# A change to a kernel

A Trainium2 kernel in Tile. Each change is traced through the code before it is run; then its result is given, and at the end why.

## The inputs

From the reference program:

~~~python
D_MODEL = 1024
BATCH = 1
SEQ = 256
DEPTH = 2
CTX_LEN = 256
GRID_W = 64
NORM_EPS = 1e-6
GDN_HEADS = 8
GDN_HEAD_DIM = 128
GDN_WIDTH = GDN_HEADS * GDN_HEAD_DIM
GDN_CHUNK = 64
QKV_CONV = 5
CMLP_GROUPS = 4
CMLP_CHUNK = 128
CMLP_WIDTH = 512
CMLP_GROUP_DIM = CMLP_WIDTH // CMLP_GROUPS
POOL_WINDOWS = (2, 4, 8, 16)
POOL_GROUPS = 4
POOL_WIDTH = 512
POOL_GROUP_DIM = POOL_WIDTH // POOL_GROUPS
N_BRANCH = 3
IN_SIZES = (GDN_WIDTH, GDN_WIDTH, GDN_WIDTH, GDN_WIDTH, 2 * GDN_HEADS, 2 * GDN_HEADS,
            CMLP_WIDTH, CMLP_WIDTH, POOL_WIDTH, N_BRANCH * D_MODEL)
IN_COLS = sum(IN_SIZES)
N_EXPERTS = 16
EXPERT_FF = 1024
EC_CAPACITY = 2
kernel_name = 'hybrid_gdn_cmlp_pool_ecmoe_dit'
~~~

The reference program's inputs, by name, type and shape:

~~~text
x: float32 [1, 256, 1024]
c: float32 [1, 1024]
ctx: float32 [1, 256, 1024]
c_ctx: float32 [1024]
w_ada: float32 [2, 1024, 6144]
b_ada: float32 [2, 6144]
norm1_w: float32 [2, 1024]
norm2_w: float32 [2, 1024]
w_in: float32 [2, 1024, 8736]
qkv_conv_w: float32 [2, 5, 3072]
gdn_a_log: float32 [2, 2, 8]
gdn_dt_bias: float32 [2, 2, 8]
gdn_norm_w: float32 [2, 128]
cmlp_ln_w: float32 [2, 512]
cmlp_ln_b: float32 [2, 512]
cmlp_w_s: float32 [2, 4, 128, 128]
cmlp_b_s: float32 [2, 4, 128]
pool_w: float32 [2, 4, 128, 128]
pool_scale: float32 [2, 512]
w_br_a: float32 [2, 1024, 1024]
w_br_b: float32 [2, 512, 1024]
w_br_c: float32 [2, 512, 1024]
w_out: float32 [2, 1024, 1024]
w_router: float32 [2, 1024, 16]
w_gate: float32 [2, 16, 1024, 1024]
w_up: float32 [2, 16, 1024, 1024]
w_down: float32 [2, 16, 1024, 1024]
final_norm_w: float32 [1024]
~~~

## The kernel

This version passes the check below. Parts that the changes do not touch are left out, as marked.

~~~python
import numpy as np
import concourse.bass as bass
from concourse import mybir
F32 = mybir.dt.float32
F32R = mybir.dt.float32r
U32 = mybir.dt.uint32
I32 = mybir.dt.int32
AF = mybir.ActivationFunctionType
ALU = mybir.AluOpType
AX = mybir.AxisListType
PSUM = bass.MemoryType.PSUM
DRAM = bass.MemoryType.DRAM
D = 1024
EPS = 1e-6
NH = 8
WINDOWS = (2, 4, 8, 16)
NE = 16
CAP = 32
BIG = 1e30
COL_Q, COL_K, COL_V, COL_Z = 0, 1024, 2048, 3072
COL_AB = 4096
COL_U, COL_VG, COL_P = 4128, 4640, 5152
COL_G = 5664
LEVELS = (1, 2, 4, 8, 16)
C_ID, C_ONE, C_CUM, C_NB, C_NM, C_IC, C_PX, C_IOTA, C_PCOL = 0, 128, 256, 512, 768, 1088, 1120, 1632, 1888
C_LEN = 1890
# ... lines 27 to 51 left out
        same = (r // (2 * b)) == (q // (2 * b))
# ... lines 53 to 62 left out
def _col_tiles(w):
    l, k, c = w.shape
    t = w.reshape(l, k // 512, 4, 128, c // 256, 256).transpose(0, 4, 1, 3, 2, 5)
    return np.ascontiguousarray(t).reshape(l, c // 256, k // 512, 128, 1024)
def _in_tiles(w):
    l = w.shape[0]
    ab = w[:, :, COL_AB:COL_AB + 32].reshape(l, 8, 128, 32).transpose(0, 2, 1, 3)
    return _col_tiles(np.concatenate([w[:, :, :COL_AB], w[:, :, COL_AB + 32:]], axis=2)), np.ascontiguousarray(ab)
def _ada_tiles(w):
    l = w.shape[0]
    t = w.reshape(l, 8, 128, 3, 2, 1024).transpose(0, 3, 4, 1, 2, 5)
    first = w[:, :, 0:2048].reshape(l, 8, 128, 2, 2, 512).transpose(0, 4, 1, 2, 3, 5).reshape(l, 2, 8, 128, 1024)
    return np.ascontiguousarray(np.concatenate([first[:, None], t[:, 1:]], axis=1))
def _expert_tiles(w):
    l, e = w.shape[:2]
    return np.ascontiguousarray(w.reshape(l, e, 4, 2, 128, D).transpose(0, 1, 2, 4, 3, 5)).reshape(l, e, 4, 128, 2 * D)
# ... lines 79 to 108 left out
PAGE = 2048
PAGES = 25
UNIT = 32
class Tl:
    def __init__(s, prog, shape, dt, space, name, lim):
        s.prog, s.shape, s.dt, s.space, s.name, s.lim = prog, list(shape), dt, space, name, lim
        n = 1
        for d in shape[1:]:
            n *= d
        s.n = n
        s.size = -(-n // UNIT) * UNIT
        s.addr, s.alive, s.left, s.first, s.last = None, False, 0, None, None
        s.writes, s.reads, s.pe = [], [], None
# ... lines 122 to 137 left out
class Page:
    def __init__(s, i, dt, cls=None):
        s.i, s.dt, s.cls, s.tile = i, dt, cls, None
    def real(s, prog):
        if s.tile is None:
            s.tile = prog.pool.tile([128, PAGE], s.dt, tag=f"page{s.i}", bufs=1, name=f"page{s.i}")
        return s.tile
class View:
    def __init__(s, tile, chain=()):
        s.tile, s.chain = tile, chain
    def __getitem__(s, i):
        return View(s.tile, s.chain + ((0, i),))
    def rearrange(s, pat, /, **kw):
        return View(s.tile, s.chain + ((1, pat, kw),))
    def bitcast(s, dt):
        return View(s.tile, s.chain + ((2, dt),))
    def to_broadcast(s, sh):
        return View(s.tile, s.chain + ((3, sh),))
    def rows(s, off, dims):
        return View(s.tile, s.chain + ((4, off, dims),))
    def ap(s, addr):
# ... lines 159 to 171 left out
    def real(s):
        return s.ap(s.tile.addr)
# ... lines 174 to 176 left out
    def __init__(s, prog, eng):
        s.prog, s.eng = prog, eng
    def __getattr__(s, fn):
        return lambda *a, **k: s.prog.record(s.eng, fn, a, k)
# ... lines 181 to 197 left out
class Prog:
    def __init__(s, nc, pool, banks, limits):
        s.nc, s.pool, s.banks = nc, pool, banks
        s.probe = Page(0, F32).real(s)
        s.ops, s.bias, s.gate, s.win, s.limits = [], 0, 0, limits["window"], limits
        s.tensor, s.vector, s.scalar, s.gpsimd = (Eng(s, (e,)) for e in ("pe", "dve", "act", "pool"))
        s.sync = Eng(s, ("dma",))
        s.ad = Eng(s, ("act", "dve"))
        s.av = Eng(s, ("act", "dve"))
    def tile(s, shape, dt=F32, name="", lim=None):
        return View(Tl(s, shape, dt, "sbuf", name, lim))
    def bank(s, name="", lim="ps"):
        return View(Tl(s, [128, 512], F32, "psum", name, lim))
    def dram(s, ap, name=""):
        t = Tl(s, list(ap.shape), F32, "dram", name, None)
        t.addr = ap
        return View(t)
# ... lines 215 to 218 left out
        op.succ, op.tiles, op.deps = [], {}, set()
# ... lines 220 to 269 left out
        def free(ap):
            n = 1
            for d in tuple(ap.shape)[1:]:
                n *= d
            return n
        def views():
            for v in list(op.a) + list(op.k.values()):
                if not isinstance(v, View) and hasattr(v, "shape") and hasattr(v, "ap"):
                    yield v
# ... lines 279 to 307 left out
    def order(s):
# ... lines 309 to 311 left out
        N = len(ops)
# ... lines 313 to 321 left out
        use = lambda t: ([("ps", 1)] if t.space == "psum" else [("sb", t.size)]) + (
            [(t.lim, 1)] if t.lim in s.limits else [])
        tiles = []
# ... lines 325 to 404 left out
        def release(t):
            t.alive = False
            for r, z in use(t):
                prof[r][front[0]:t.last + 1] -= z
            give(t, t.addr)
# ... lines 410 to 421 left out
        same = {"pe": 0.0, "act": 155.0, "dve": 130.0, "pool": 105.0, "dma": 1000.0}
# ... lines 423 to 427 left out
        def backlog(o, x):
            return sum(ops[y[1]].cost[o] for y in ready[o] if y < x and len(ops[y[1]].eng) == 1 and not started[y[1]])
# ... lines 430 to 539 left out
    def emit(s, out):
        eng = {"pe": s.nc.tensor, "act": s.nc.scalar, "dve": s.nc.vector, "pool": s.nc.gpsimd, "dma": s.nc.sync}
        r = lambda v: v.real() if isinstance(v, View) else v
        for op in out:
            a, k, fn = [r(v) for v in op.a], {n: r(v) for n, v in op.k.items()}, op.fn
            if fn == "copy":
                fn = "tensor_copy"
                if op.on == "act":
                    a, fn = a + [AF.Copy], "activation"
            if fn == "scale":
                if op.on == "act":
                    fn, a, k = "activation", a[:2] + [AF.Copy], dict(scale=a[2])
                else:
                    fn, a, k = "tensor_scalar", a + [None], dict(op0=ALU.mult)
            if fn == "affine":
                if op.on == "act":
                    fn, a, k = "activation", a[:2] + [AF.Identity], dict(scale=a[2], bias=a[3])
                else:
                    fn, k = "tensor_scalar", dict(op0=ALU.mult, op1=ALU.add)
            op.inst = getattr(eng[op.on], fn)(*a, **k)
ROOMY = 8
CREDIT, REFILL, START = 320.0, 256 / 3700.0, 250.0
XAT = (3, 7)
CALLS = (-3, -1)
EAT = 8
EARLY = 2
FIRST = -600
SPLIT = (0, 0)
LAST = (1, 0)
GATE = 3
LATE = 300
ORDER = ((), (0,1), (2,3), ())
FILL = (1,)
TURNS = ("bsbspbsbsbpbpbpb", "sspssp")
ROOM = dict(w=0, wa=0)
EVERY = (0.7, 1.0)
NY = 1
WIN = (2000, 1200, 5000)
class Mix:
    def __init__(s, l, k, full):
        s.l, s.k, s.full = l, k, full
        s.off, s.qoff = 256 * k, 256 * k if l == 0 else 0
        s.ya = [None] * 4
class Net:
    def __init__(s, tc, t, out, dbg=None):
        s.tc, s.t, s.out = tc, t, out
    def act(s, out, in_, func, **kw):
        s.nc.scalar.activation(out, in_, func, **kw)
    def tt(s, out, a, b, op, eng=None):
        (eng or s.nc.vector).tensor_tensor(out, a, b, op=op)
    def mm(s, out, lhsT, rhs, start, stop, chk=True):
        s.nc.tensor.matmul(out, lhsT, rhs, start=start, stop=stop, skip_group_check=not chk)
    def bc_rows(s, ap, off, dims):
        if isinstance(ap, View):
            return ap.rows(off, dims)
        return bass.AP(tensor=ap.tensor, offset=ap.offset + off, ap=[[0, 128]] + dims)
    def mod_rows(s, l, k, c):
        return s.modd[l][c // 2].rows((64 * (c % 2) + k) * 512, [[32 * 512, 2], [1, 512]])
    def bank(s, name):
        return s.p.bank(name)
    def rsqrt(s, out, x, shape):
        V = s.nc.vector
        y = s.p.tile([128] + shape, F32, name="rq")
        p = s.p.tile([128] + shape, F32, name="rq")
        V.tensor_scalar(out.bitcast(I32), x.bitcast(I32), -0.5, float(0x5f3759df), op0=ALU.mult, op1=ALU.add)
        for _ in range(2):
            s.tt(y, out, out, ALU.mult)
            s.tt(y, y, x, ALU.mult)
            V.tensor_scalar(p, y, 0.375, -1.25, op0=ALU.mult, op1=ALU.add)
            s.tt(p, p, y, ALU.mult)
            V.scalar_tensor_tensor(out, p, 1.875, out, op0=ALU.add, op1=ALU.mult)
    def rms_scale(s, out, ss):
        v = s.p.tile([128, 2], F32, name="rm")
        s.nc.vector.tensor_scalar(v, ss, 1.0 / D, EPS, op0=ALU.mult, op1=ALU.add)
        s.rsqrt(out, v, [2])
    def run(s):
        tc, t = s.tc, s.t
        limits = dict(w=3, hi=4, wa=4, wi=16, we=18, fill=0.94, window=800, spare=0, clock=4096 / 1.2, share=0.5, room=ROOM)
        with tc.tile_pool(name="sb", bufs=1) as sb, tc.tile_pool(name="ps", bufs=1, space=PSUM) as ps, \
                tc.tile_pool(name="dram", bufs=1, space=DRAM) as dp, tc.manual_schedule():
            banks = [ps.tile([128, 512], F32, name=f"bank{i}") for i in range(8)]
            s.p = s.nc = Prog(tc.nc, sb, banks, limits)
            s.modd = [[s.p.dram(dp.tile([128, 512], F32, name=f"mod{l}{g}")) for g in range(3)] for l in range(2)]
            s.rowsd = [[s.p.dram(dp.tile([48, 256], F32, name=f"rows{l}{k}")) for k in range(2)] for l in range(2)]
            s.record()
            s.p.emit(s.p.order())
    def record(s):
        nc, t, p = s.nc, s.t, s.p
        craw = p.tile([128, 8, 2], F32, name="craw")
        nc.sync.dma_start(craw, t["cs"])
        s.cst = p.tile([128, C_LEN], F32, name="cst")
        nc.sync.dma_start(s.cst[:, 0:C_CUM], t["cst"][:, 0:C_CUM])
        c = s.cst
        s.ident = c[:, C_ID:C_ID + 128]
# ... lines 634 to 639 left out
        s.iota = c[:, C_IOTA:C_IOTA + 256]
        s.pcol = c[:, C_PCOL:C_PCOL + 2]
        s.cs32 = p.tile([128, 8, 32], F32, name="cs32")
        nc.vector.memset(s.cs32, 0.0)
        cth = p.tile([128, 8, 2], F32, name="cth")
        s.act(cth, craw, AF.Tanh, scale=0.5)
        nc.vector.tensor_scalar(cth, cth, 0.5, 0.5, op0=ALU.mult, op1=ALU.add)
        s.tt(s.cs32[:, :, 0:2], cth, craw, ALU.mult)
        s.sel4 = p.tile([4, 4, 32], F32, name="sel4")
        nc.vector.tensor_copy(s.sel4, s.ident[0:4, 0:4, None].to_broadcast([4, 4, 32]))
        s.xs = [None, None]
        s.rows = [t["ctx"], t["x"]]
        s.xin = [p.tile([128, 2, D], F32, name="xin") for _ in range(2)]
        s.small = {}
        for n, sh in (("n1", [128, 2, 8]), ("conv", [128, 2, 24, 5]), ("psc", [128, 2, 4]), ("wr", [128, 2, 8, 16]),
                      ("alog", [128, 2, 16]), ("dtb", [128, 2, 16]), ("gnw", [128, 2])):
            s.small[n] = p.tile(sh, F32, name="sm_" + n)
        nc.sync.dma_start(s.small["n1"], t["n1"])
        s.A1 = p.tile([128, 2, 2, 8], F32, name="A1")
        s.B1 = p.tile([128, 2, 2, 8], F32, name="B1")
        s.later, s.calls, s.halves, s.shT, s.shw = [], 0, 0, {}, {}
        s.selA = p.tile([128, 2, 2], F32, name="selA")
        i4 = s.ident.rearrange("p (h a r) -> p h a r", h=2, a=2)
        s.tt(s.selA, i4[:, 0, :, 0:2], i4[:, 1, :, 0:2], ALU.add)
        for n, _ in enumerate(s.ada_in(0)):
            if n == EAT:
                s.mark = len(p.ops)
            if n in XAT:
                k = XAT.index(n)
                nc.sync.dma_start(s.xin[k], s.rows[k].rearrange("(t p) d -> p t d", p=128))
        p.bias = LATE
        nc.sync.dma_start(s.cst[:, C_CUM:C_LEN], t["cst"][:, C_CUM:C_LEN])
        for n in ("conv", "psc", "wr", "gnw"):
            nc.sync.dma_start(s.small[n], t[n])
        for n, w in (("alog", 16), ("dtb", 16)):
            nc.sync.dma_start(s.small[n], s.bc_rows(t[n], 0, [[w, 2], [1, w]]))
        p.bias = 0
        s.wr = p.tile([128, 2, 8, 32], F32, name="wr32")
        nc.gpsimd.memset(s.wr, 0.0)
        nc.vector.tensor_copy(s.wr[:, :, :, 0:16], s.small["wr"])
        nc.vector.tensor_scalar(s.small["gnw"], s.small["gnw"], 0.5, None, op0=ALU.mult)
        for l in range(2):
            s.layer(l)
    def pump(s, every):
        s.calls += every
        while s.later and s.calls >= 1:
            s.calls -= 1
            win, s.p.win = s.p.win, 10 ** 9
            if next(s.later[0], None) is None:
                s.later.pop(0)
            s.p.win = win
    def flush(s):
        while s.later:
            s.pump(1)
    def layer(s, l):
# ... lines 695 to 697 left out
        ms = (c, x)
        p.win = WIN[0]
        s.hh = [p.tile([128, 2, 512], F32R, name="hh") for _ in range(4)]
        s.hl = [p.tile([128, 2, 512], F32R, name="hl") for _ in range(4)]
        if l == 0:
            hs = [s.norm_T(m, *s.norm(m)) for m in ms]
        else:
            ns = [s.norm(m) for m in ms]
            hs = [s.norm_T(m, *a) for m, a in zip(ms, ns)]
        for m, h32 in zip(ms, hs):
            s.start(m, h32)
        s.later.append(s.ada(l, ((1, (0, 1)), (2, (0,) if LAST[l] else (0, 1)))))
        if l == 0:
            s.later.append(s.ada_in(1))
        s.every, s.calls = EVERY[l], CALLS[l]
        s.gdn(l, ms, s.side(l, ms))
        s.flush()
        r = s.moe_start(l, (0, 1) if l == 0 else (1,))
# ... lines 716 to 727 left out
    def ada(s, l, parts):
        nc, t = s.nc, s.t
        for g, halves in parts:
            ps = s.bank("ada")
            js = [j for a in halves for j in (2 * a, 2 * a + 1)]
            for k2 in range(4):
                ws = {}
                for kt in (2 * k2, 2 * k2 + 1):
                    for a in halves:
                        w = s.p.tile([128, 2, 512], F32, name="wada", lim="wa")
                        nc.sync.dma_start(w.rearrange("p a b -> p (a b)"), t["w_ada"][l, g, a, kt])
                        ws[kt, a] = w
                if k2 == 0:
                    b = s.p.tile([4, 512], F32, name="bada")
                    nc.sync.dma_start(b, t["b_ada"][l, g * 2048:g * 2048 + 2048].rearrange("(j c) -> j c", j=4))
                    for j in js:
                        s.mm(ps[32 * j:32 * j + 32, :], s.sel4[:, j, :], b, True, False)
                for kt in (2 * k2, 2 * k2 + 1):
                    for j in js:
                        s.mm(ps[32 * j:32 * j + 32, :], s.cs32[:, kt, :], ws[kt, j // 2][:, j % 2, :], False, kt == 7)
                yield 1
                yield 1
            mr = s.p.tile([128, 512], F32, name="mr")
            r = slice(32 * js[0], 32 * js[-1] + 32)
            s.p.av.copy(mr[r, :], ps[r, :])
            nc.sync.dma_start(s.modd[l][g][r, :], mr[r, :])
            if g == 1:
                s.shift(l, mr)
    def shift(s, l, mr):
# ... lines 757 to 761 left out
        s.shT[l] = s.p.tile([128, 2, 8], F32, name="shT")
# ... lines 763 to 768 left out
        part = s.p.tile([128, 2], F32, name="shp")
# ... lines 770 to 773 left out
        s.shw[l] = s.p.tile([128, 2, 16], F32, name="shw")
        nc.vector.tensor_copy(s.shw[l], out[:, 0:64].rearrange("p (r e) -> p r e", r=2)[:, :, 0:16])
    def ada_in(s, l):
        nc, t = s.nc, s.t
        for hf in range(2):
            ps = s.bank("ada")
            for kt in range(8):
                w = s.p.tile([128, 2, 512], F32, name="wada", lim="wi" if l == 0 else "wa")
                nc.sync.dma_start(w.rearrange("p a b -> p (a b)"), t["w_ada"][l, 0, hf, kt])
                if kt == 0:
                    b = s.p.tile([2, 512], F32, name="bada")
# ... lines 785 to 791 left out
            mr = s.p.tile([128, 512], F32, name="mr")
# ... lines 793 to 802 left out
    def wsplit(s, src):
# ... lines 804 to 808 left out
        w = s.p.tile([128, 4, 256], F32, name="w", lim="w")
        nc.sync.dma_start(w.rearrange("p k c -> p (k c)"), src)
        hl = s.p.tile([128, 2, 4, 256], F32R, name="hl", lim="hi")
# ... lines 812 to 817 left out
        s.p.bias = 0
        return hi, lo
    def block(s, x, kt):
        return x[kt] if len(x[0].tile.shape) == 2 else x[kt // 2][:, kt % 2, :]
    def proj(s, src, rng, xh=None, xl=None):
# ... lines 823 to 833 left out
        for u in range(n // 256):
            ps = s.bank("pj")
            v, bl = (ps[:, None, :], (u,)) if n == 512 else (ps.rearrange("p (b c) -> p b c", b=2), (0, 1))
            ops = [(b, 4 * kh + k, k, a, wt, xt) for kh, a in order for b in bl for k in range(4)
                   for wt, xt in ((w[kh][0], xh), (w[kh][0], xl), (w[kh][1], xh))]
            for z, (b, kt, k, a, wt, xt) in enumerate(ops):
                s.mm(v[:, b - bl[0], a[0]:a[1]], wt[:, k, 128 * b:128 * b + 128],
                     s.block(xt, kt)[:, rng.start + a[0]:rng.start + a[1]], z == 0, z == len(ops) - 1, chk=False)
            units.append((v, slice(bl[0], bl[-1] + 1)))
        return units
    def proj_tok(s, src, offs, xh=None, xl=None):
# ... lines 845 to 848 left out
        for o in offs:
            v = s.bank("pj").rearrange("p (b c) -> p b c", b=2)
            ops = [(i, 4 * kh + k, k, wt, xt) for kh, (hi, lo) in enumerate(w) for i in range(2) for k in range(4)
                   for wt, xt in ((hi, xh), (hi, xl), (lo, xh))]
            for z, (i, kt, k, wt, xt) in enumerate(ops):
                s.mm(v[:, i, :], xt[kt // 2][:, kt % 2, o + 128 * i:o + 128 * i + 128], wt[:, k, :], z == 0,
                     z == len(ops) - 1, chk=False)
            out.append(v)
        return out
    def start(s, m, h32):
        m.cl = s.p.tile([128, 2, 8, 16], F32, name="cl")
        s.decays(m.l, m.k, h32, m.cl)
    def gdn(s, l, ms, side):
        p = s.p
        Y, X = [], []
        for r in range(NY):
            Y.append(p.tile([128, 2, 8, 128], F32, name="Y"))
            s.nc.gpsimd.memset(Y[r], 0.0)
            X.append(p.tile([128, 2, 8, 32], F32, name="X64"))
            s.nc.gpsimd.memset(X[r], 0.0)
        full = [m for m in ms if m.full]
        qkv, zs = {}, {}
        def keys():
            for j in range(4):
                qkv[j] = {}
                yield from s.heads_in(l, j, ms, qkv[j])
                for z in ORDER[j]:
                    zs[z] = s.heads_z(l, z, full)
                    yield 1
        import itertools
        work = itertools.chain(keys(), side)
        take = lambda n: [next(work, None) for _ in range(n)]
        take(3)
        sol = {}
        for _ in s.heads_solve(ms, 0, qkv[0], Y[0], X[0], sol):
            take(FILL[0])
        for j in range(4):
            p.win = WIN[1]
            o, now, sol = {}, sol, {}
            while j < 3 and len(qkv.get(j + 1, ())) < len(ms):
                take(1)
            scan = s.scans(ms, j, qkv[j], now, o)
            solve = s.heads_solve(ms, j + 1, qkv[j + 1], Y[(j + 1) % NY], X[(j + 1) % NY], sol) if j < 3 else iter(())
            for c in TURNS[j > 2]:
                if c == "p":
                    take(1)
                else:
                    next(scan if c == "s" else solve, None)
            for g in (scan, solve):
                for _ in g:
                    pass
            while j not in zs:
                take(1)
            for i, m in enumerate(full):
                s.heads_out(m, j, o[m.k], qkv[j][m.k][4], zs[j][i])
        p.win = WIN[2]
        for _ in work:
            pass
    def norm(s, m):
        nc, l, k = s.nc, m.l, m.k
        x = s.xin[k] if l == 0 else s.p.tile([128, 2, D], F32, name="xin")
        ss = s.p.tile([128, 2], F32, name="ss")
        xr = x if l == 0 else s.xs[k]
        h32 = s.p.tile([128, 8, 256], F32, name="h32")
        n = 1 if l == 0 else 2
        part = ss[:, :, None] if n == 1 else s.p.tile([128, 2, n], F32, name="ssh")
        w = D // n
        for i in range(2):
            for h in range(n):
                s.act(h32.rearrange("p a b -> p (a b)")[:, 1024 * i + w * h:1024 * i + w * h + w], xr[:, i, w * h:w * h + w],
                      AF.Square, accum_out=part[:, i, h:h + 1])
        if n > 1:
            nc.vector.reduce_sum(ss, part, axis=AX.X)
        rs = s.p.tile([128, 2], F32, name="rstd")
        s.rms_scale(rs, ss)
        return x, xr, h32, rs
    def norm_T(s, m, x, xr, h32, rs):
        nc, l, k = s.nc, m.l, m.k
        for i in range(2):
            s.p.ad.scale(x[:, i, :], xr[:, i, :], rs[:, i:i + 1])
        ts = slice(m.off, m.off + 256)
        for kk in range(4):
            ps = s.bank("hT").rearrange("p (a b) -> p a b", a=2)
            for a in range(2):
                for i in range(2):
                    kt = 2 * kk + a
                    nc.tensor.transpose(ps[:, a, 128 * i:128 * i + 128], x[:, i, 128 * kt:128 * kt + 128], s.ident)
            for a in range(2):
                kt = 2 * kk + a
                s.p.ad.affine(h32[:, kt, :], ps[:, a, :], s.A1[:, l, k, kt:kt + 1], s.B1[:, l, k, kt:kt + 1])
            s.p.av.copy(s.hh[kk][:, :, ts], h32[:, 2 * kk:2 * kk + 2, :])
            s.tt(s.hl[kk][:, :, ts], h32[:, 2 * kk:2 * kk + 2, :], s.hh[kk].bitcast(F32)[:, :, ts], ALU.subtract,
                 nc.vector)
        return h32
    def decays(s, l, k, h32, cl):
        nc = s.nc
        V = nc.vector
        w = s.p.tile([128, 8, 32], F32, name="wab")
# ... lines 947 to 949 left out
        T = lambda n: s.p.tile([128, 2, 16], F32, name=n)
# ... lines 951 to 977 left out
        ea = s.p.tile([128, 16], F32, name="ea")
        s.act(ea, s.small["alog"][:, l, :], AF.Exp)
        V.tensor_scalar(ea, ea, -1.0, None, op0=ALU.mult)
        g = s.p.tile([128, 2, 16], F32, name="g")
# ... lines 982 to 1000 left out
        rw = s.p.tile([128, 256], F32, name="rw")
        V.tensor_copy(rw[0:48, :], tp[0:48, 0:256])
        nc.sync.dma_start(s.rowsd[l][k], rw[0:48, :])
    def cols32(s, name, ws, xs):
        ps = s.bank(name + "g")
        for r in range(2):
            for g in range(4):
                s.mm(ps[32 * g:32 * g + 32, 0:256], ws[4 * r + g], xs[4 * r + g], r == 0, r == 1)
        part = s.p.tile([128, 256], F32, name=name + "p")
        s.p.av.copy(part, ps[:, 0:256])
        out = s.bank(name)
        for i in range(2):
            s.mm(out[:, 32 * i:32 * i + 32], part[:, 128 * i:128 * i + 128], s.identc, True, True)
        return out
    def conv_silu(s, l, units, blk, out):
        cw = s.small["conv"]
        eng = s.nc.vector
        for v, bs in units:
            nb, n = (bs.stop - bs.start, out.tile.shape[2])
            raw = s.p.tile([128, nb, n], F32, name="raw")
            s.act(raw, v, AF.Copy)
            for b in range(nb):
                st = lambda a: a.rearrange("p (s t) -> p s t", t=256)
                acc, c, x = s.p.tile([128, n], F32, name="acc"), cw[:, l, blk + bs.start + b, :], st(raw[:, b, :])
# ... lines 1025 to 1033 left out
    def to_tokens(s, src, off, name):
        ps = s.bank(name).rearrange("p (t h c) -> p t h c", t=2, h=2)
        for i in range(2):
            for h in range(2):
                s.nc.tensor.transpose(ps[:, i, h, :], src[:, h, off + 128 * i:off + 128 * i + 128], s.ident)
        return ps
    def norms(s, src, n):
        S = n // 256
        q2 = s.p.tile([128, 2, n], F32, name="q2")
# ... lines 1043 to 1049 left out
        part = s.p.tile([128, 128 * S], F32, name="ssp")
# ... lines 1051 to 1054 left out
        out = s.p.tile([128, S, 2, 2], F32, name="ssq")
# ... lines 1056 to 1058 left out
    def win(s, l, first, block):
        return s.t["w_in"][l, (first - 32 * (first > COL_AB)) // 256 + block]
    def heads_in(s, l, j, ms, out):
# ... lines 1062 to 1064 left out
        kf = s.p.tile([128, 2, 512], F32, name="kf")
# ... lines 1066 to 1068 left out
        vf = s.p.tile([128, 2, 512], F32, name="vf")
        s.conv_silu(l, s.proj(col(COL_V), al), 16 + 2 * j, vf)
        vts = []
        for m in ms:
            vts.append(s.p.tile([128, 2, 2, 128], F32, name="vt"))
            s.act(vts[-1], s.to_tokens(vf, m.off, "vp"), AF.Copy)
        yield 1
        qT = s.p.tile([128, 2, qs.stop - qs.start], F32, name="qT")
        s.conv_silu(l, s.proj(col(COL_Q), qs), 2 * j, qT)
        sq = s.norms(qT, qs.stop - qs.start)
# ... lines 1079 to 1081 left out
    def keys(s, m, kf):
        nc = s.nc
        kp = s.to_tokens(kf, m.off, "kp")
        ss = s.p.tile([128, 2, 2], F32, name="ssk")
        for i in range(2):
            for h in range(2):
                sq = s.p.tile([128, 128], F32, name="sq")
                s.act(sq, kp[:, i, h, :], AF.Square, accum_out=ss[:, i, h:h + 1])
        rk = s.p.tile([128, 2, 2], F32, name="rk")
        nc.vector.tensor_scalar(ss, ss, 4.0 * EPS, None, op0=ALU.add)
        s.rsqrt(rk, ss, [2, 2])
        kt = s.p.tile([128, 2, 2, 128], F32, name="kt")
        for i in range(2):
            for h in range(2):
                s.p.ad.scale(kt[:, i, h, :], kp[:, i, h, :], rk[:, i, h:h + 1])
        kps = s.bank("kTp").rearrange("p (h c) -> p h c", h=2)
        for i in range(2):
            for h in range(2):
                nc.tensor.transpose(kps[:, h, 128 * i:128 * i + 128], kt[:, i, h, :], s.ident)
        kT = s.p.tile([128, 2, 256], F32, name="kT")
        s.act(kT, kps, AF.Copy)
        return kt, kT
    def scans(s, ms, j, qkv, sol, o):
        S = None
        for m in ms:
            box = []
            for _ in s.heads_scan(m, j, qkv[m.k], sol[m.k], S, box):
                yield 1
            o[m.k], S = box
    def heads_solve(s, ms, j, qkv, Y, XF, out):
        MT = [s.p.tile([128, 8, 128], F32, name="MT") for d in range(2)]
        part = {}
        for z, m in enumerate(ms):
            part[m.k] = s.products(m, j, qkv[m.k], [a[:, 4 * z:4 * z + 4, :] for a in MT])
            yield 1
        yield from s.inverse(MT, Y, XF)
        out.update({m.k: (Y[:, :, 4 * z:4 * z + 4, :],) + part[m.k] for z, m in enumerate(ms)})
    def products(s, m, j, qkv, MT):
        nc, l, k, full, cl = s.nc, m.l, m.k, m.full, m.cl
        B4 = [128, 2, 2, 128]
        kt, kT, vt, qT, _ = qkv
        col = s.col(cl, j)
        attn = qt = None
        if full:
            attn = s.p.tile([128, 2, 2, 2, 128], F32, name="attn")
            qt = s.p.tile([128, 2, 2, 2, 128], F32, name="qt")
        for i in range(2):
            ts = slice(128 * i, 128 * i + 128)
            E, Eb = s.p.tile(B4, F32, name="E"), s.p.tile(B4, F32, name="Eb")
# ... lines 1131 to 1149 left out
        return attn, qt
    def col(s, cl, j):
        return lambda i, kind: cl[:, i, kind, 4 * j:4 * j + 4].rearrange("p (d h) -> p d h", d=2)
    def heads_scan(s, m, j, qkv, sol, S, out):
        nc, k, full, cl = s.nc, m.k, m.full, m.cl
        V = nc.vector
        B4 = [128, 2, 2, 128]
        kt, kT, vt, _, _ = qkv
# ... lines 1158 to 1160 left out
        if full:
            o = s.p.tile(B4, F32, name="o")
        for n in range(2):
            vb = s.p.tile(B4, F32, name="vb")
            kd = s.p.tile(B4, F32, name="kd")
# ... lines 1166 to 1186 left out
            vn = s.p.tile(B4, F32, name="vn")
# ... lines 1188 to 1207 left out
            S2 = s.p.tile(B4, F32, name="S")
# ... lines 1209 to 1217 left out
            S = S2
            yield 1
        out += [o, S]
    def heads_z(s, l, j, ms):
        B4 = [128, 2, 2, 128]
        out = []
        for zv in s.proj_tok(s.win(l, COL_Z, j), [m.off for m in ms]):
            zv = zv.rearrange("p t (h c) -> p t h c", h=2)
            zs = s.p.tile(B4, F32, name="zs")
            s.act(zs, zv, AF.Tanh, scale=0.5)
            s.nc.vector.scalar_tensor_tensor(zs, zs, 1.0, zv, op0=ALU.add, op1=ALU.mult)
            out.append(zs)
        return out
    def heads_out(s, m, j, o, sq4, zs):
        nc = s.nc
        V = nc.vector
        B4 = [128, 2, 2, 128]
        so = s.p.tile([128, 2, 2], F32, name="so")
        for i in range(2):
            for h in range(2):
                s.act(s.p.tile([128, 128], F32, name="osq"), o[:, i, h, :], AF.Square, accum_out=so[:, i, h:h + 1])
        V.scalar_tensor_tensor(so, so, 1.0 / 128, sq4, op0=ALU.mult, op1=ALU.add)
        ro = s.p.tile([128, 2, 2], F32, name="ro")
# ... lines 1241 to 1244 left out
        yp = s.bank("yp").rearrange("p (h c) -> p h c", h=2)
# ... lines 1246 to 1248 left out
        m.ya[j] = s.p.tile([128, 2, 256], F32, name="ya")
        s.act(m.ya[j], yp, AF.Copy, scale=s.small["gnw"][:, m.l:m.l + 1])
    def inverse(s, MT, Y, XF):
        nc = s.nc
        V = nc.vector
        C4 = [128, 2, 8, 32]
        Q = [slice(32 * q, 32 * q + 32) for q in range(4)]
        flat = lambda a: a.rearrange("p d u c -> p (d u c)")
        units = [(d, u) for d in range(2) for u in range(8)]
        def c4(name):
            return s.bank(name).rearrange("p (d u c) -> p d u c", d=2, u=8)
        YT = s.p.tile(C4, F32, name="Yc")
# ... lines 1261 to 1266 left out
        X = s.p.tile(C4, F32, name="Xc")
        V.transpose(flat(X), flat(YT))
        for lv in range(1, 5):
# ... lines 1270 to 1273 left out
            Pn = s.p.tile(C4, F32, name="Pn")
# ... lines 1275 to 1279 left out
            X2 = s.p.tile(C4, F32, name="Xc")
            s.tt(flat(X2), flat(X), flat(qq), ALU.add)
            X = X2
            YT = s.p.tile(C4, F32, name="Yc")
# ... lines 1284 to 1295 left out
        Pn = s.p.tile([128, 8, 32], F32, name="P32")
# ... lines 1297 to 1302 left out
        yc = s.p.tile([128, 8, 32], F32, name="Y32")
# ... lines 1304 to 1311 left out
        H = (slice(0, 64), slice(64, 128))
# ... lines 1313 to 1316 left out
        Pn = s.p.tile([128, 8, 64], F32, name="P64")
# ... lines 1318 to 1325 left out
    def chunk_mlp(s, l, ms, rng, yb):
        nc, t = s.nc, s.t
        V = nc.vector
        lnw = s.p.tile([128, 512], F32, name="lnw")
        nc.sync.dma_start(lnw, s.bc_rows(t["lnw"], 512 * l, [[1, 512]]))
        lnb = s.p.tile([128, 512], F32, name="lnb")
        nc.sync.dma_start(lnb, s.bc_rows(t["lnb"], 512 * l, [[1, 512]]))
        wsb = s.p.tile([128, 4, 128], F32, name="wsb")
        nc.sync.dma_start(wsb, t["ws"][:, l])
        bsb = s.p.tile([128, 512], F32, name="bsb")
        nc.sync.dma_start(bsb, s.bc_rows(t["bs"], 512 * l, [[1, 512]]))
        vgs = [s.p.tile([128, 2, 512], F32, name="vg") for m in ms]
# ... lines 1338 to 1341 left out
        for vg in vgs:
            mv = s.p.tile([128, 2, 2], F32, name="mv")
            for i in range(2):
                bn = s.p.tile([128, 6], F32, name="bn")
                V.bn_stats(bn, vg[:, i, :])
                V.bn_aggr(mv[:, i, :], bn)
            rs = s.p.tile([128, 2], F32, name="lnr")
            ve = s.p.tile([128, 2], F32, name="ve")
# ... lines 1350 to 1355 left out
        for c in range(2):
            ug = s.p.tile([128, 2, rng.stop - rng.start], F32, name="ug")
# ... lines 1358 to 1360 left out
            for z, vg in enumerate(vgs):
# ... lines 1362 to 1366 left out
                mx = s.p.tile([128, 2, 2, 128], F32, name="mx")
# ... lines 1368 to 1371 left out
    def pooling(s, l, ms, yc):
        nc, t = s.nc, s.t
        pwb = s.p.tile([128, 4, 128], F32, name="pwb")
        nc.sync.dma_start(pwb, t["pw"][:, l])
        pts = [s.p.tile([128, 2, 512], F32, name="pt") for m in ms]
# ... lines 1377 to 1380 left out
        for z, (m, p) in enumerate(zip(ms, pts)):
            for c in range(2):
                if m.k == 0:
                    pm = s.p.tile([128, 2, 2, 256], F32, name="pm")
# ... lines 1385 to 1395 left out
                pl = s.p.tile([128, 2, 256], F32, name="pl")
# ... lines 1397 to 1402 left out
    def split_x(s, src, name):
        hi, lo = [], []
        if src[0].tile.n > 512:
            src = [x[:, b, :] for x in src for b in range(2)]
        for x in src:
            sh = [128, 512] if x.tile.n > 512 else list(x.tile.shape)
            hi.append(s.p.tile(sh, F32R, name=name + "h"))
            lo.append(s.p.tile(sh, F32R, name=name + "l"))
            s.p.av.copy(hi[-1], x)
            s.tt(lo[-1], x, hi[-1].bitcast(F32), ALU.subtract)
        return hi, lo
    def side(s, l, ms):
        t, V = s.t, s.nc.vector
        ms = [m for m in ms if m.full]
# ... lines 1417 to 1420 left out
        new = lambda name: s.p.tile([128, 2, n], F32, name=name)
# ... lines 1422 to 1448 left out
    def merge(s, m):
        l, k, nc, t = m.l, m.k, s.nc, s.t
        V = nc.vector
        if s.xs[k] is None:
            s.xs[k] = s.p.tile([128, 2, D], F32, name="xs")
            nc.sync.dma_start(s.xs[k], s.rows[k].rearrange("(t p) d -> p t d", p=128))
        x = s.xs[k]
        row = lambda name, ap: (lambda r: (nc.sync.dma_start(r, ap), r)[1])(s.p.tile([128, D], F32, name=name))
# ... lines 1457 to 1460 left out
        m.h = s.p.tile([128, 2, D], F32, name="h2")
        m.ss = s.p.tile([128, 2, 4], F32, name="ss2")
# ... lines 1463 to 1465 left out
        for c in range(4):
# ... lines 1467 to 1469 left out
            y = s.p.tile([128, 2, 256], F32, name="mgs")
# ... lines 1471 to 1473 left out
        for c in range(4):
# ... lines 1475 to 1478 left out
            tm = s.p.tile([128, 2, 256], F32, name="tm")
            s.tt(tm, v, g1[:, None, cs].to_broadcast([128, 2, 256]), ALU.mult)
            s.tt(x[:, :, cs], x[:, :, cs], tm, ALU.add)
            sq = s.p.tile([128, 2, 256], F32, name="sq2")
# ... lines 1483 to 1485 left out
            if c == 2:
                s.act(s.p.tile([128, 1], F32, name="warm"), m.ss[:, 0, 0:1], AF.Exp, scale=0.0)
            hT = s.p.tile([128, 2, 256], F32, name="h2T")
# ... lines 1489 to 1495 left out
    def route(s, m, XT, so):
        nc, t, l, k, h = s.nc, s.t, m.l, m.k, m.h
        V, G = nc.vector, nc.gpsimd
        if True:
            ss = s.p.tile([128, 2], F32, name="ss3")
            V.reduce_sum(ss, m.ss, axis=AX.X)
            rs = s.p.tile([128, 2], F32, name="rs2")
            s.rms_scale(rs, ss)
            lp = s.cols32("lg", [s.wr[:, l, kt, :] for kt in range(8)], [m.hT[kt // 2][:, kt % 2, :] for kt in range(8)])
            lg = s.p.tile([128, 2, 16], F32, name="lgs")
            for i in range(2):
                V.scalar_tensor_tensor(lg[:, i, :], lp[:, 32 * i:32 * i + 16], rs[:, i:i + 1], s.shw[l][:, k, :], op0=ALU.mult, op1=ALU.add)
            hh = [s.p.tile([128, D], F32R, name="h2h") for _ in range(2)]
            hl = [s.p.tile([128, D], F32R, name="h2l") for _ in range(2)]
            mx = s.p.tile([128, 2], F32, name="mx")
            V.reduce_max(mx, lg, axis=AX.X)
            V.tensor_scalar(mx, mx, -1.0, None, op0=ALU.mult)
            af = s.p.tile([128, 2, 16], F32, name="af")
            sm = s.p.tile([128, 2], F32, name="sm")
# ... lines 1515 to 1521 left out
            aT = s.p.tile([16, 2, 256], F32, name="aT")
            V.tensor_copy(aT[:, 0, :], tp[0:16, 0:256])
            tw = s.p.tile([16, CAP], F32, name="tw")
            ti = s.p.tile([16, CAP], U32, name="ti")
# ... lines 1526 to 1532 left out
            tf = s.p.tile([16, CAP], F32, name="tf")
            V.tensor_copy(tf, ti)
            for i in range(2):
                for z in range(2):
                    e = slice(512 * z, 512 * z + 512)
                    s.act(h[:, i, e], h[:, i, e], AF.Copy, scale=rs[:, i:i + 1])
                    s.act(hh[i][:, e], h[:, i, e], AF.Copy)
                    s.tt(hl[i][:, e], h[:, i, e], hh[i][:, e].bitcast(F32), ALU.subtract, G)
            bd = s.p.tile([16, NE, CAP], F32R, name="bd")
            s.tt(bd, tf[:, None, :].to_broadcast([16, NE, CAP]),
                 s.ident[0:16, 0:16, None].to_broadcast([16, NE, CAP]), ALU.mult)
            onesr = s.p.tile([16, 128], F32R, name="onesr")
            s.p.win = 60
# ... lines 1546 to 1549 left out
            P = s.p.tile([128, 2, NE * CAP], F32R, name="P")
            for i in range(2):
                V.tensor_scalar(P[:, i, :], ip, s.pcol[:, i:i + 1], None, op0=ALU.is_equal)
            cp = s.bank("colT")
            for q in range(4):
                r = slice(32 * q, 32 * q + 32)
                s.mm(cp[r, 0:4], tf, s.ident[0:16, q:16:4], True, True)
                s.mm(cp[r, 4:8], tw, s.ident[0:16, q:16:4], True, True)
            ct = s.p.tile([128, 8], F32, name="ct")
            s.act(ct, cp[:, 0:8], AF.Copy)
            PT = s.p.tile([128, 4, 256], F32, name=f"PT{k}")
            for g in range(4):
                G.tensor_scalar(PT[:, g, :], s.iota, ct[:, g:g + 1], ct[:, 4 + g:5 + g], op0=ALU.is_equal, op1=ALU.mult)
            for kt in range(8):
                xp = s.bank("xg")
                ks = slice(128 * kt, 128 * kt + 128)
                for i in range(2):
                    s.mm(xp, hh[i][:, ks], P[:, i, :], i == 0, False)
                    s.mm(xp, hl[i][:, ks], P[:, i, :], False, i == 1)
                xv = xp.rearrange("p (e c) -> p e c", e=NE)
                sh = s.shT[l][:, k, kt:kt + 1]
                if kt % 2:
                    s.act(XT[kt][:, :, so:so + CAP], xv, AF.Identity, bias=sh)
                else:
                    V.tensor_scalar(XT[kt][:, :, so:so + CAP], xv, sh, None, op0=ALU.add)
        return PT
    def moe_start(s, l, streams):
        n = len(streams)
        XT = [s.p.tile([128, NE, CAP * n], F32, name="XT") for _ in range(8)]
        return dict(l=l, streams=streams, XT=XT, PT=[], g2=[])
    def moe_route(s, r, m):
        l, k = m.l, m.k
        r["PT"].append(s.route(m, r["XT"], CAP * len(r["PT"])))
    def moe(s, r):
        nc, t = s.nc, s.t
        l, streams, XT, PT, g2 = r["l"], r["streams"], r["XT"], r["PT"], r["g2"]
        n = len(streams)
        ns = CAP * n
        xs = [s.xs[k] for k in streams]
        last = l == 1
        for k in streams:
            g = s.p.tile([128, D], F32, name=f"g2{k}")
            s.nc.sync.dma_start(g, s.mod_rows(l, k, 5))
            g2.append(g)
        for e in range(NE):
            s.expert(l, e, n, ns, XT, g2)
            if e % 4 == 3:
                for z, k in enumerate(streams):
                    for i in range(2):
                        for dh in range(2):
                            ds = slice(512 * dh, 512 * dh + 512)
                            cb = s.bank("cmb")
                            s.mm(cb, PT[z][:, e // 4, 128 * i:128 * i + 128], s.yst[z][:, ds], True, True)
                            s.tt(xs[z][:, i, ds], xs[z][:, i, ds], cb, ALU.add)
        if last:
            s.final(xs[0])
    def final(s, x):
        nc = s.nc
        fw = s.p.tile([128, D], F32, name="fw")
        nc.sync.dma_start(fw, s.bc_rows(s.t["fnw"], 0, [[1, D]]))
        o = s.p.tile([128, 2, D], F32, name="fo")
        sq = s.p.tile([128, 2, D], F32, name="sq2")
        ss = s.p.tile([128, 2, 2], F32, name="ssf")
        for i in range(2):
            for h in range(2):
                cs = slice(512 * h, 512 * h + 512)
                s.act(sq[:, i, cs], x[:, i, cs], AF.Square, accum_out=ss[:, i, h:h + 1])
                s.tt(o[:, i, cs], x[:, i, cs], fw[:, cs], ALU.mult, nc.gpsimd)
        s2 = s.p.tile([128, 2], F32, name="ssf")
        nc.vector.reduce_sum(s2, ss, axis=AX.X)
        rs = s.p.tile([128, 2], F32, name="rsf")
        s.rms_scale(rs, s2)
        for i in range(2):
            s.p.ad.scale(o[:, i, :], o[:, i, :], rs[:, i:i + 1])
            nc.sync.dma_start(s.out[128 * i:128 * i + 128, :], o[:, i, :])
    def wexp(s, src):
        w = s.p.tile([128, 2, D], F32, name="we", lim="we")
        s.nc.sync.dma_start(w.rearrange("p k c -> p (k c)"), src)
        return w
    def expert(s, l, e, n, ns, XT, g2):
        nc, t = s.nc, s.t
        V = nc.vector
        if e % 4 == 0:
            s.yst = [s.p.tile([128, D], F32, name="yst") for z in range(n)]
        wg, wu, wd = t["w_gate"][l, e], t["w_up"][l, e], t["w_down"][l, e]
        hid = s.p.tile([128, 512], F32, name="hid")
        sg = s.p.tile([128, 512], F32, name="sg")
        if n == 2:
            ga, up = s.bank("ga"), s.bank("up")
        else:
            ga = up = s.bank("gu")
        for kk in range(4):
            a = s.wexp(wg[kk])
            b = s.wexp(wu[kk])
            s.p.bias = FIRST if e == 0 else 0
            for q in range(2):
                kt = 2 * kk + q
                for z, (w, ps) in enumerate(((a, ga), (b, up))):
                    for hf in range(2):
                        r = 64 * hf if n == 2 else 64 * z + 32 * hf
                        s.mm(ps[r:r + ns, :], XT[kt][:, e, :], w[:, q, 512 * hf:512 * hf + 512], kt == 0, kt == 7)
            s.p.bias = 0
        r = slice(0, 128) if n == 2 else slice(64, 128)
        s.act(sg[r], ga[0:r.stop - r.start], AF.Silu)
        s.tt(hid[r], sg[r], up[r], ALU.mult)
        m = r.stop - r.start
        tp = s.bank("hT")[:, 0:4 * m].rearrange("p (c m) -> p c m", c=4)
        for c in range(4):
            nc.tensor.transpose(tp[:, c, :], hid[r, 128 * c:128 * c + 128], s.ident[r, r])
        hT = s.p.tile([128, 4, 2, ns], F32, name="hT")
        V.tensor_copy(hT.rearrange("p c h s -> p c (h s)"), tp)
        yp = s.bank("yp")
        nq = 2 if n == 2 else 4
        w = D // nq
        for kk in range(4):
            a = s.wexp(wd[kk])
            for q in range(2):
                ft = 2 * kk + q
                for dq in range(nq):
                    s.mm(yp[ns * dq:ns * dq + ns, 0:w], hT[:, ft % 4, ft // 4, :], a[:, q, w * dq:w * dq + w],
                         ft == 0, ft == 7)
        ro = 32 * (e % 4)
        for z in range(n):
            for dq in range(nq):
                r, cs = slice(ns * dq + 32 * z, ns * dq + 32 * z + 32), slice(w * dq, w * dq + w)
                s.tt(s.yst[z][ro:ro + 32, cs], yp[r, 0:w], g2[z][r, cs], ALU.mult)
def build(tc, t, out):
    Net(tc, t, out).run()
def kernel(**inputs):
    import concourse.bacc as _bacc
    import concourse.tile as _tile
    from concourse.bass_utils import run_bass_kernel_spmd as _run
    nc = _bacc.Bacc("TRN2", target_bir_lowering=False, num_devices=1)
    arrays, t = {}, {}
    for name, a in _layouts(inputs).items():
        arrays[f"in_{name}_dram"] = a
        t[name] = nc.dram_tensor(f"in_{name}_dram", a.shape, mybir.dt.from_np(a.dtype), kind="ExternalInput").ap()
    out = nc.dram_tensor("out_0_dram", (256, D), F32, kind="ExternalOutput").ap()
# ... lines 1688 to 1692 left out
~~~

## The check

Each version is built for the chip and then run in the instruction-level simulator with its race detector on. The run must end, and the outputs must be finite and agree with the reference within bounds. A version can fail by a data race, a semaphore race, a deadlock, NaN or inf, wrong values, a read of memory that it has not written, or a refusal by the build. The simulator fills memory that was never written with NaN and refuses most reads of bytes that still belong to an earlier tile. Tile gives a tile its slot at its first write; tiles of one tag take their slots in the order in which the code first writes them, while other ready work may be reordered; a deadlock over slots is found when the kernel is built.

## Change 1, to the kernel above

~~~diff
--- before.py
+++ after.py
@@ -567,6 +567,8 @@
 SPLIT = (0, 0)
 LAST = (1, 0)
 GATE = 3
+AHEAD = (0, 1)
+ORDERZ = ((0,), (1, 0))
 LATE = 300
 ORDER = ((), (0,1), (2,3), ())
 FILL = (1,)
@@ -702,9 +704,9 @@
         if l == 0:
             hs = [s.norm_T(m, *s.norm(m)) for m in ms]
         else:
-            ns = [s.norm(m) for m in ms]
-            hs = [s.norm_T(m, *a) for m, a in zip(ms, ns)]
-        for m, h32 in zip(ms, hs):
+            ns = [s.norm(m) for m in (x, c)]
+            hs = [s.norm_T(m, *a) for m, a in zip((x, c), ns)]
+        for m, h32 in zip(ms if l == 0 else (x, c), hs):
             s.start(m, h32)
         s.later.append(s.ada(l, ((1, (0, 1)), (2, (0,) if LAST[l] else (0, 1)))))
         if l == 0:
@@ -876,6 +878,7 @@
                     zs[z] = s.heads_z(l, z, full)
                     yield 1
         import itertools
+        ahead = [next(side) for _ in range(AHEAD[l])]
         work = itertools.chain(keys(), side)
         take = lambda n: [next(work, None) for _ in range(n)]
         take(3)
@@ -1572,7 +1575,19 @@
                     s.act(XT[kt][:, :, so:so + CAP], xv, AF.Identity, bias=sh)
                 else:
                     V.tensor_scalar(XT[kt][:, :, so:so + CAP], xv, sh, None, op0=ALU.add)
-        return PT
+            PL = None
+            if l == 0:
+                return PT, PL
+            cl = s.bank("colL")
+            for q in range(4):
+                r = slice(32 * q, 32 * q + 32)
+                s.mm(cl[r, 0:1], tf, s.ident[0:16, NE - 1:NE], True, True)
+                s.mm(cl[r, 1:2], tw, s.ident[0:16, NE - 1:NE], True, True)
+            c2 = s.p.tile([128, 2], F32, name="ct2")
+            s.act(c2, cl[:, 0:2], AF.Copy)
+            PL = s.p.tile([128, 256], F32, name=f"PL{k}")
+            G.tensor_scalar(PL, s.iota, c2[:, 0:1], c2[:, 1:2], op0=ALU.is_equal, op1=ALU.mult)
+        return PT, PL
     def moe_start(s, l, streams):
         n = len(streams)
         XT = [s.p.tile([128, NE, CAP * n], F32, name="XT") for _ in range(8)]
@@ -1591,42 +1606,67 @@
             g = s.p.tile([128, D], F32, name=f"g2{k}")
             s.nc.sync.dma_start(g, s.mod_rows(l, k, 5))
             g2.append(g)
+        nq = 2 if n == 2 else 4
+        w = D // nq
+        g2l = None
+        if last:
+            g2l = s.p.tile([128, w], F32, name="g2l")
+            for dq in range(nq):
+                q = slice(ns * dq, ns * dq + ns)
+                s.act(g2l[q, :], g2[0][q, w * dq:w * dq + w], AF.Copy)
+        zs = ORDERZ[n - 1]
+        parts = [(i, dh) for i in range(2) for dh in range(2)]
+        ds = lambda dh: slice(512 * dh, 512 * dh + 512)
+        fin = None
         for e in range(NE):
-            s.expert(l, e, n, ns, XT, g2)
-            if e % 4 == 3:
-                for z, k in enumerate(streams):
-                    for i in range(2):
-                        for dh in range(2):
-                            ds = slice(512 * dh, 512 * dh + 512)
-                            cb = s.bank("cmb")
-                            s.mm(cb, PT[z][:, e // 4, 128 * i:128 * i + 128], s.yst[z][:, ds], True, True)
-                            s.tt(xs[z][:, i, ds], xs[z][:, i, ds], cb, ALU.add)
+            if e == NE - 1 and last:
+                fin = {}
+                for i, dh in parts:
+                    cb = fin[i, dh] = s.bank("fin")
+                    s.mm(cb, s.ident, xs[0][:, i, ds(dh)], True, False, chk=False)
+                    s.mm(cb, PT[0][0][0:96, 3, 128 * i:128 * i + 128], s.yst[0][0:96, ds(dh)], False, False, chk=False)
+            yl = s.expert(l, e, n, ns, XT, g2, g2l)
+            if e % 4 == 3 and not (last and e == NE - 1):
+                s.combine(xs, PT, zs, e // 4, 128)
         if last:
-            s.final(xs[0])
-    def final(s, x):
+            for i, dh in parts:
+                for h in range(2):
+                    r = slice(64 * dh + 32 * h, 64 * dh + 32 * h + 32)
+                    s.mm(fin[i, dh][:, 256 * h:256 * h + 256], PT[0][1][r, 128 * i:128 * i + 128], yl[r, :], False, True, chk=False)
+            s.final(fin)
+    def combine(s, xs, PT, zs, g, rows):
+        for z in zs:
+            s.p.bias = 60 * (z == 0 and len(zs) == 2 and g == 3)
+            for i in range(2):
+                for dh in range(2):
+                    d = slice(512 * dh, 512 * dh + 512)
+                    cb = s.bank("cmb")
+                    s.mm(cb, PT[z][0][0:rows, g, 128 * i:128 * i + 128], s.yst[z][0:rows, d], True, True)
+                    s.tt(xs[z][:, i, d], xs[z][:, i, d], cb, ALU.add)
+        s.p.bias = 0
+    def final(s, fin):
         nc = s.nc
         fw = s.p.tile([128, D], F32, name="fw")
         nc.sync.dma_start(fw, s.bc_rows(s.t["fnw"], 0, [[1, D]]))
         o = s.p.tile([128, 2, D], F32, name="fo")
-        sq = s.p.tile([128, 2, D], F32, name="sq2")
         ss = s.p.tile([128, 2, 2], F32, name="ssf")
-        for i in range(2):
-            for h in range(2):
-                cs = slice(512 * h, 512 * h + 512)
-                s.act(sq[:, i, cs], x[:, i, cs], AF.Square, accum_out=ss[:, i, h:h + 1])
-                s.tt(o[:, i, cs], x[:, i, cs], fw[:, cs], ALU.mult, nc.gpsimd)
+        for (i, h), x in fin.items():
+            cs = slice(512 * h, 512 * h + 512)
+            s.act(s.p.tile([128, 512], F32, name="sqf"), x, AF.Square, accum_out=ss[:, i, h:h + 1])
+            s.tt(o[:, i, cs], x, fw[:, cs], ALU.mult)
         s2 = s.p.tile([128, 2], F32, name="ssf")
         nc.vector.reduce_sum(s2, ss, axis=AX.X)
         rs = s.p.tile([128, 2], F32, name="rsf")
         s.rms_scale(rs, s2)
+        nc.vector.tensor_scalar(o[:, 0, :], o[:, 0, :], rs[:, 0:1], None, op0=ALU.mult)
+        s.act(o[:, 1, :], o[:, 1, :], AF.Copy, scale=rs[:, 1:2])
         for i in range(2):
-            s.p.ad.scale(o[:, i, :], o[:, i, :], rs[:, i:i + 1])
             nc.sync.dma_start(s.out[128 * i:128 * i + 128, :], o[:, i, :])
     def wexp(s, src):
         w = s.p.tile([128, 2, D], F32, name="we", lim="we")
         s.nc.sync.dma_start(w.rearrange("p k c -> p (k c)"), src)
         return w
-    def expert(s, l, e, n, ns, XT, g2):
+    def expert(s, l, e, n, ns, XT, g2, g2l):
         nc, t = s.nc, s.t
         V = nc.vector
         if e % 4 == 0:
@@ -1668,6 +1708,10 @@
                 for dq in range(nq):
                     s.mm(yp[ns * dq:ns * dq + ns, 0:w], hT[:, ft % 4, ft // 4, :], a[:, q, w * dq:w * dq + w],
                          ft == 0, ft == 7)
+        if l == 1 and e == NE - 1:
+            yl = s.p.tile([128, w], F32, name="yl")
+            s.tt(yl, yp[:, 0:w], g2l, ALU.mult)
+            return yl
         ro = 32 * (e % 4)
         for z in range(n):
             for dq in range(nq):
~~~

### Trace

1. The hunks in order.
- Constants `AHEAD`, `ORDERZ`.
- `layer`: for l=1, norm, `norm_T` and `start` run in the order (x, c).
- `gdn`: `AHEAD[l]` pieces of `side` are taken first.
- `route`: new bank "colL", tiles "ct2" [128,2] and "PL" [128,256]; it returns a pair.
- `moe`: tile "g2l" [128,256]; four banks "fin" opened before expert 15 of layer 1; the last group of layer 1 skips `combine`.
- `combine`: the old loop with stream order and a bias.
- `final`: reads PSUM banks; square scratch "sqf"; multiply moved from gpsimd to vector.
- `expert`: takes `g2l`; expert 15 of layer 1 returns "yl" [128,256].
- Left out in part: layer, side, record, give, place, alloc, base. Nothing is guessed about them.

2. Layer order. `ns = [s.norm(m) for m in (x, c)]`, then `zip((x, c), ns)` and `zip(... (x, c), hs)`. Trip one pairs x with its own tuple and h32, trip two pairs c. `norm_T` writes `s.hh[kk][:, :, ts]` with `ts` from `m.off` = 256 or 0, so the halves remain disjoint. `m.cl` is set on each object. Layer 0 uses `ms` everywhere. The pairing is right.

3. `AHEAD`. For l=0 the range is empty. For l=1 one `next(side)` runs before `keys()`. Does a piece of side work need something that `keys` makes? Its printed inputs are `ms`, `s.t` and, by the `proj` signatures, `hh`/`hl`, all written by `norm_T` before `s.gdn`. The body of `side` is largely left out, so its first yield cannot be read. `chain` continues the same generator, so no piece is repeated or lost.

4. "colL". For q=3: `r` = 96:128, `s.mm(cl[r, 0:1], tf, s.ident[0:16, 15:16])`, stationary [16,32], moving [16,1], output [32,1]: row c gets `tf[15, c]`. The second matmul gives `tw[15, c]` in column 1. All four quadrants of both columns are written, so `s.act(c2, cl[:, 0:2], AF.Copy)` reads only written words. The second `start=True` in the quadrant clears written-bits, not data, as the Trainium skill's PSUM page says; nothing accumulates afterwards. `c2` is SBUF, hence legal for the gpsimd `tensor_scalar`; `PL` has `s.iota` [128,256] as input. The result is expert 15's selection repeated on each 32-row group.

5. The pair. `r["PT"].append(s.route(...))` stores (PT, PL). Readers: `PT[z][0]` in `combine`, `PT[0][0]` and `PT[0][1]` in `moe`. Layer 0 returns (PT, None) and never reads the second. No printed reader expects a bare PT.

6. `g2l`. n=1 gives ns=32, nq=4, w=256. dq=0 writes rows 0:32 from columns 0:256; dq=3 writes rows 96:128 from 768:1024. All 128 rows are filled. In `expert`, `yp[32*dq:32*dq+32, 0:256]` is filled for dq 0..3 with the same column mapping, and `w` is defined there before use. `yl = yp * g2l` has one PSUM input and one SBUF input, which is legal on vector.

7. Opening "fin". At e=15, `s.yst` is the tile made at e=12; experts 12, 13, 14 wrote rows 0:32, 32:64, 64:96. The read is `[0:96]`, all written, and PT rows 0:96 of group 3 are experts 12..14. Rows 96:128 of `yst` stay unwritten in this group. Is anyone reading them? `combine` is skipped by `not (last and e == NE - 1)`. Closed. The identity matmul with `start=True` covers 512 columns × 128 partitions, so all bits are set before the two accumulating kinds. `xs[0]` has received groups 0..2 through `combine` by then.

8. Closing "fin". (dh,h) = (0,0): r = 0:32, columns 0:256 of bank dh=0; (0,1): r = 32:64, columns 256:512, global 256:512 = dq 1; (1,1): r = 96:128, global 768:1024 = dq 3. `yl` rows 32*dq hold exactly those columns, and `PL[r]` selects expert 15's slots. The values agree. Row start 96 with 32 rows is an allowed tile position according to the skill's TensorE page.

9. Do the row tiles collide? h=0 and h=1 use different row tiles (r0, r0+32) and write one bank in all quadrants, back to back on PE. The PSUM page warns that different row tiles writing one bank × quadrant at once raise a collision on the chip, and that queue order is not protection there. This is a real silicon hazard. The check is made in the simulator; nothing printed shows whether its detector models overlap inside the PE queue. TensorE matmuls complete in program order by the TensorE page, so as two accesses of one engine they are ordered. The hazard stays open as a risk, not as a shown failure.

10. Banks. From opening to `final`, four "fin" banks are held. Expert 15 adds "gu", "hT", "yp": at most 4 + 3 = 7 of 8. In recorded order a way through exists. Could `order` start "gu" of several experts and "fin" early and starve "hT"? `release` keeps a profile `prof[r][front[0]:t.last + 1]` over recorded positions for resource "ps", which points to future demand being counted, but the admission lines are left out.

11. `final`. For each bank, ACT reads it with `Square` and accumulates into `ss[:, i, h:h+1]`; vector reads the same bank in `s.tt(o[:, i, cs], x, fw[:, cs])`. Two engines reading one bank at once would be a conflict. The banks are Tile tiles, and Tile orders any two engines on the same bank of a tensor. `o` is then scaled row block by row block: vector for i=0, ACT for i=1, each after `rs`. The gpsimd read has gone, as a PSUM source requires. "sqf" has no reader, like "osq". Four `ss` words cover i,h; `reduce_sum` reads all.

12. `combine`. For layer 0, zs=(1,0): z=1 then 0, distinct `xs`. `s.p.bias` returns to 0 after the loop, and biases only priority. For layer 1, zs=(0,). The arithmetic equals the old loop.

13. SBUF growth: PL, g2l and yl take 256 words each, while "sq2" of 2048 words is replaced by 512-word tiles. No pressure follows.

14. Weighing. Values, lifetimes, initial writes and operand legality come out consistent. The riskiest new access is the pair of `fin` matmuls from two row tiles into one bank, ordered only by the in-order PE queue; then the four long-held banks, at most 7 of 8. Neither is shown to fail the check, so the forecast is a pass with these two as the remaining doubt.

Verdict before the run: it passes the check (chance of passing: 77 in 100).

### Result

The version failed with a data race.

~~~text
PsumBankConflict: PSUM bank conflict (core 0): PE WRITE(bank4_69) and the earlier PE WRITE(bank4_69) both use PSUM bank 4, partitions 0-31, and nothing orders them: the earlier instruction is PE instruction #13580 and engine PE is only synchronized with PE instructions through #13579. PSUM collision: two Tensor Engine matmuls from different row tiles (stationary operands at SBUF partitions 0 and 32, tiling mode 32x128) write the same PSUM bank quadrant (partitions 0-127 and 0-127) without ordering. The PE array runs different row tiles of one tiling mode concurrently; on trn2 this is NRT error 1004 (PSUM_COLLISION) at 4 or more fp32 columns per matmul and silently wrong sums at 1-2 columns.
Prior Instruction I-19092 :  PE Matmult wait:S[DVE_49]>=2427 out=[dt.float32@bank4_69_set:[[512, 128], [1, 256]]] in=[dt.float32@page14_19090_set:[[2048, 32], [1, 256]], dt.float32@page10_17113_set+256:[[2048, 32], [1, 128]]] start_tensor_calc=False stop_tensor_calc=True tile_size=(32, 128) tile_position=(0, 0) 
Current Instruction I-19093 :  PE Matmult out=[dt.float32@bank4_69_set+256:[[512, 128], [1, 256]]] in=[dt.float32@page14_19090_set+65536:[[2048, 32], [1, 256]], dt.float32@page10_17113_set+65792:[[2048, 32], [1, 128]]] start_tensor_calc=False stop_tensor_calc=True tile_size=(32, 128) tile_position=(32, 0)  update:S[PE_49]+=2
~~~

## Trying a fix

Step 9 found it: I-19092 is the `h` = 0 matmul (tile position (0, 0)) and I-19093 the `h` = 1 one ((32, 0), output +256), both in bank 4. Queue order does not separate row tiles; one 128-row matmul per `fin` bank, over a zero-padded `yl`, does.

~~~diff
--- before.py
+++ after.py
@@ -1631,7 +1631,5 @@
         if last:
             for i, dh in parts:
-                for h in range(2):
-                    r = slice(64 * dh + 32 * h, 64 * dh + 32 * h + 32)
-                    s.mm(fin[i, dh][:, 256 * h:256 * h + 256], PT[0][1][r, 128 * i:128 * i + 128], yl[r, :], False, True, chk=False)
+                s.mm(fin[i, dh], PT[0][1][:, 128 * i:128 * i + 128], yl[:, ds(dh)], False, True, chk=False)
             s.final(fin)
     def combine(s, xs, PT, zs, g, rows):
@@ -1710,6 +1708,9 @@
                          ft == 0, ft == 7)
         if l == 1 and e == NE - 1:
-            yl = s.p.tile([128, w], F32, name="yl")
-            s.tt(yl, yp[:, 0:w], g2l, ALU.mult)
+            yl = s.p.tile([128, D], F32, name="yl")
+            V.memset(yl, 0.0)
+            for dq in range(nq):
+                r = slice(ns * dq, ns * dq + ns)
+                s.tt(yl[r, w * dq:w * dq + w], yp[r, 0:w], g2l[r, :], ALU.mult)
             return yl
         ro = 32 * (e % 4)
~~~

Each `fin` bank now gets one closing matmul over all 128 rows, so no two row tiles meet there. Every 256-column block of `yl` is nonzero only in its own 32 rows, so the full `PL` gives the same sums, and the memset leaves no unwritten word. `yl` grows from 256 to 1024 words, and vector runs five operations where one stood. The four held banks and values not yet compared are the remaining risk; a pass is likely. Chance of passing: 86 in 100.

The patched version passed the check.

The run confirms that one 128-row matmul per `fin` bank removes the collision and keeps the values within bounds; the patched version was not run on a chip. This cures the fault: no second row tile is left to run beside the first. It gives up the 32-row closing matmuls and the single multiply for `yl`, and adds a memset. Four copies of `PL`, each zero outside one 32-row group, would be another place for the zeros; that was not run.

## Why change 1 failed

The Trainium skill's PSUM page decides the case: different row tiles may not write one bank × quadrant at the same time, and software has to keep them apart. Disjoint columns give no protection.

Before the change, the loop in `moe` closed the last group with one matmul over all 128 rows of `yst` per "cmb" bank, so no "cmb" bank had two row tiles.

The fault is real on a chip too: at 256 fp32 columns per matmul, the message and the skill both give error 1004.

The trace in hindsight. Step 9 went wrong after naming the right pair: it held that "as two accesses of one engine they are ordered". Finishing in program order does not stop two row tiles from running at the same time: the Trainium skill's TensorE page shows them starting about 4 ns apart. The step set the PSUM page's warning aside as a matter of what the detector models.

The printed slices settle it: `r = slice(64 * dh + 32 * h, ...)` changes the row tile with `h`, while `fin[i, dh]` does not. Step 14 then called this a doubt and forecast a pass, although the pair occurs in each of the four banks. The bound of at most 7 banks in step 10 and the column mappings in steps 6 and 8 hold.

To carry over. When a change slices a matmul's contraction rows into row tiles, of 32 rows here, list for each PSUM bank the row tiles that write it. Two different ones of one tiling mode that write the same quadrant, with no wait between them, can collide, even on one in-order queue and with disjoint columns.
